# A change to a kernel

A Trainium2 kernel in raw Bass. Each change is traced through the code before it is run; then its result is given, and at the end why.

## The inputs

From the reference program:

~~~python
D_MODEL = 1024
BATCH = 1
SEQ = 256
DEPTH = 2
CTX_LEN = 256
GRID_W = 64
HEAD_DIM = 64
NA_WIDTH = D_MODEL // 2
NA_HEADS = NA_WIDTH // HEAD_DIM
NA_WIN_ROWS = 8
NA_WIN_COLS = 16
NA_QCB = 16
NA_KCB = 32
RW_WIDTH = D_MODEL // 4
RW_HEADS = RW_WIDTH // HEAD_DIM
RW_DECAY_RANK = 64
RW_A_RANK = 64
RW_GATE_RANK = 128
RW_LORA = RW_DECAY_RANK + RW_A_RANK + RW_GATE_RANK
RW_IN = 3 * RW_WIDTH + 2 * RW_LORA
RW_GN_EPS = 64e-5
CV_WIDTH = D_MODEL // 4
CV_CONV_LEN = 31
MIX_WIDTH = NA_WIDTH + RW_WIDTH + CV_WIDTH
IN_WIDTH = 3 * NA_WIDTH + RW_IN + 2 * CV_WIDTH
D_FF = 2816
N_EXPERTS = 8
TOP_K = 2
D_FF_EXPERT = 3584
MOE_BLOCK = 128
N_DENSE_LAYERS = (DEPTH + 1) // 2
N_MOE_LAYERS = DEPTH // 2
RMS_EPS = 1e-6
LN_EPS = 1e-5
D_MIX = D_MODEL
N_Q_HEADS = 8
N_KV_HEADS = 2
GQA_GROUP = N_Q_HEADS // N_KV_HEADS
ATTN_W = N_Q_HEADS * HEAD_DIM
KV_W = N_KV_HEADS * HEAD_DIM
N_SG_HEADS = 4
SG_W = N_SG_HEADS * HEAD_DIM
SG_CHUNK = 128
N_CONV_GROUPS = 4
CONV_K = 3
Q_BLOCK = 128
def setup_inputs(seed=0):
    out = dict(first_inputs(seed))
    for name, value in second_inputs(seed + 1).items():
        if name != "x":
            out[name + "_2"] = value
    return out
def setup_inputs(seed=0):
    import zlib
    import numpy as np
    out = dict(_drawn_inputs(seed))
    spreads = {}
    factors = {'norm1_g': 4.32,
     'na_rpb': 8.0,
     'rw_w2': 3.552,
     'rw_k_k': 3.847,
     'rw_k_a': 3.358,
     'rw_gn_g': 5.64,
     'rw_gn_b': 5.291,
     'cv_dw_b': 4.106,
     'cv_ln_g': 8.0,
     'cv_ln_b': 6.199,
     'norm1_g_2': 3.796,
     'q_norm_g_2': 86.993,
     'k_norm_g_2': 83.574,
     'sg_norm_g_2': 45.24,
     'norm2_g_2': 19.362,
     'norm2_g': 3.282,
     'sg_b_2': 4.489}
    for name, (base, spread) in spreads.items():
        noise = np.random.default_rng([zlib.crc32(name.encode()), seed]).standard_normal(out[name].shape)
        drawn = base * np.exp(spread * noise) if base else spread * noise
        out[name] = jnp.asarray(drawn.astype(out[name].dtype))
    for name, factor in factors.items():
        out[name] = (out[name] * factor).astype(out[name].dtype)
    return out
~~~

## The kernel

This version passes the check below. Parts that the changes do not touch are left out, as marked.

~~~python
from contextlib import ExitStack
import numpy as np
import concourse.bass as bass
from concourse import mybir
F32 = mybir.dt.float32
F32R = mybir.dt.float32r
ACT = mybir.ActivationFunctionType
ALU = mybir.AluOpType
AX = mybir.AxisListType
P = 128
D = 1024
KT = D // P
CTX, LAT = 256, 256
T = CTX + LAT
# ... lines 15 to 19 left out
D_FF, D_FFE, N_EXP = 2816, 3584, 8
# ... lines 21 to 24 left out
CH = 64
# ... lines 26 to 46 left out
P2_COLS = _at
CON = {}
_at = 0
for _name, _n in [("mean_d", 128), ("head_sum", 128), ("ident", 128), ("eye64", 64), ("mask_zr", 512),
# ... lines 51 to 57 stand in the diff
EPS_RMS, EPS_LN, EPS_GN, EPS_KK = 0, 1, 2, 3
def constants():
    c = np.zeros((P, CON_COLS), np.float32)
    def put(name, a):
        lo, hi = CON[name]
        c[:a.shape[0], lo:hi] = a
    p = np.arange(P)
    put("mean_d", np.full((P, P), 1.0 / D))
    put("head_sum", (p[:, None] // DH == p[None, :] // DH) * 1.0)
    put("ident", np.eye(P))
    put("eye64", (p[:, None] % CH == np.arange(CH)[None, :]) * 1.0)
    row = (p % CH)[:, None]
    col = np.arange(CH)[None, :]
# ... lines 71 to 74 left out
    put("mask_zr", np.concatenate([np.concatenate(x, 1) for x in
                                   [(fwd_st, fwd_in)] * 2 + [(bwd_st, bwd_in)] * 2], 1))
    put("mask_dt", np.concatenate(two(fwd_st * same, bwd_st * same), 1))
    put("mask_d", np.concatenate(two(bwd_st * same, fwd_st * same), 1))
    put("mask_l", np.concatenate(two(bwd_st * (1 - same), fwd_st * (1 - same)), 1))
    put("not_first", np.tile((np.arange(T) % CH != 0) * 1.0, (P, 1)))
    f = p % DH
    axis, half, freq = f // 32, (f % 32) // 16, f % 16
    inv = (1.0 / (10000.0 ** (np.arange(16, dtype=np.float32) * np.float32(2.0) / np.float32(32)))).astype(np.float32)
    tok = np.arange(LAT)
    pos = np.where(axis[:, None] == 0, tok[None, :] // 64, tok[None, :] % 64).astype(np.float32)
    ang = pos * inv[freq][:, None]
    put("cos", np.cos(ang).astype(np.float32))
    put("sin", (np.sin(ang) * np.where(half == 0, -1.0, 1.0)[:, None]).astype(np.float32))
    partner = np.where(half == 0, p + 16, p - 16)
    put("swap", (p[:, None] == partner[None, :]) * 1.0)
    qc, kc = (p % 64)[:, None], np.arange(64)[None, :]
    ws = np.clip(qc - 8, 0, 48)
    inside = (kc >= ws) & (kc < ws + 16)
    put("win", inside * 1.0)
    put("out_win", np.where(inside, 0.0, NEG))
    put("sel", np.concatenate([(p[0:8, None] == e) * np.ones((1, P)) for e in range(4)], 1))
    lo, _ = CON["eps"]
    for at, v in ((EPS_RMS, 1e-6), (EPS_LN, 1e-5), (EPS_GN, 64e-5), (EPS_KK, 1e-12)):
        c[:, lo + at] = v
# ... lines 100 to 105 stand in the diff
    return c
class Steps:
    def __init__(self, signal, names):
        self.s, self.names, self.i = signal, names, 0
        self.h = signal.h
    def one(self, name):
        assert self.names[self.i] == name, (self.names[self.i], name)
        self.i += 1
        return self.s.one()
    def at(self, name):
        return self.s.at(self.names.index(name) + 1)
# ... lines 117 to 119 left out
    def one(self, times=1):
        self.m += times
        return 1
    def at(self, k):
        return max(self.n + k, 0) if isinstance(k, int) else k + self.n
def build(nc, parts, xt_in, ct_in, con_in, par1_in, par2_in, lora_in, gate2_in, router_in, bias_in,
# ... lines 126 to 129 left out
    def S(name):
        if name not in sems:
            sems[name] = Signal(ctx.enter_context(nc.semaphore(name)))
        return sems[name]
# ... lines 134 to 143 left out
    passes = ctx.enter_context(nc.sbuf_tensor("passes", [P, 1], mybir.dt.int32))
    ct = sb("condition_buf", KT * 32)
    arena = sb("arena", ARENA)
    banks = ctx.enter_context(nc.psum_tensor("banks", [P, 8 * 512], F32))
# ... lines 148 to 152 left out
    v3 = lambda a, n: a.rearrange("p (a b) -> p a b", a=n)
    xT, hT, mixT = (v3(b[:, :], KT) for b in (x_buf, h_buf, mix_buf))
    bank = lambda i: banks[:, i * 512:(i + 1) * 512]
    C = lambda name: con[:, CON[name][0]:CON[name][1]]
# ... lines 157 to 163 left out
        def __init__(self, at=0, buf=None, size=ARENA):
            self.at, self.buf, self.size = at, buf or arena, size
        def take(self, cols, n=None):
            a = self.buf[:, self.at:self.at + cols]
            self.at += cols
            assert self.at <= self.size, self.at
            return v3(a, n) if n else a
# ... lines 171 to 177 left out
    stream = {"put": 0, "got": 0, "skew": 0, "ahead": 0}
    phase = {"n": 0}
    def end_phase():
        phase["n"] += 1
        met = S("phase_met")
        goal = 4 * phase["n"]
# ... lines 184 to 201 left out
    def load_parts(sp, count):
        for _ in range(count):
            n = stream["put"]
            if n >= RING:
                sp.wait_ge(used.h, n - RING + 1)
            sp.dma_start(slots[:, n % RING, :], parts[n - stream["skew"], :, :]).then_inc(loaded[n % RING].h, 16)
            stream["put"] += 1
    def load_looped(sp, trips):
        n0 = stream["put"]
        with sp.Fori(0, trips) as i:
            for j in range(RING):
                n = n0 + j
                sp.wait_ge(used.h, i * RING + (n - RING + 1))
                sp.dma_start(slots[:, n % RING, :], parts[bass.ds(i * RING + (n - stream["skew"]), 1), :, :]
                             .rearrange("a p n -> p (a n)")).then_inc(loaded[n % RING].h, 16)
        stream["put"] += trips * RING
# ... lines 218 to 222 left out
    def split_high(act, high, n, m, i=None, times=1):
# ... lines 224 to 229 left out
        act.activation(high[:, m % depth, :], slots[:, n % RING, :], ACT.Copy).then_inc(w_high.h, w_high.one(times))
    def split_low(dve, high, n, m, i=None, times=1):
        goal = m + 1 - stream["ahead"]
        dve.wait_ge(w_high.h, w_high.at(goal) if i is None else w_high.at(i * RING + goal))
        dve.tensor_tensor(low_slots[:, n % RING, :], slots[:, n % RING, :], high[:, m % high.shape[1], :].bitcast(F32),
                          ALU.subtract).then_inc(w_low.h, w_low.one(times))
# ... lines 236 to 240 left out
    class Ahead:
# ... lines 242 to 244 left out
        def split_high(self, act):
            for j in range(self.count):
# ... lines 247 to 250 left out
                act.activation(self.high[:, j, :], slots[:, n % RING, :], ACT.Copy).then_inc(w_high.h, w_high.one())
        def split_low(self, dve):
            for j in range(self.count):
                n = self.first + j
                dve.wait_ge(w_high.h, w_high.at(self.here + j + 1))
                dve.tensor_tensor(low_slots[:, n % RING, :], slots[:, n % RING, :], self.high[:, j, :].bitcast(F32),
                                  ALU.subtract).then_inc(w_low.h, w_low.one())
    halves_of = {"h": (hT, v3(mix_split[:, :], KT), v3(h_split[:, :], KT)),
# ... lines 259 to 263 left out
    class Squares:
        def __init__(self, cols, at, buf=None):
# ... lines 266 to 277 left out
        def sum(self, pe, k, before=0):
            pe.wait_ge(self.squared.h, self.squared.at(before + k + 1))
# ... lines 280 to 282 left out
    class Normed:
# ... lines 284 to 303 left out
        def high(self, act, k):
            act.wait_ge(self.scaled.h, self.scaled.at(KT * self.nth + k + 1))
            _, high, low = halves_of["h"]
            if self.shift:
                for s in self.streams:
                    c = slice(s * CTX, (s + 1) * CTX)
                    ins = act.activation(high[:, k, c], hT[:, k, c], ACT.Identity, bias=self.shift(k, s))
# ... lines 311 to 452 left out
    def project(tiles, tokens, which, high, after=None):
        ready, free = S("tile_ready"), {"act": S("tile_free_act"), "dve": S("tile_free_dve")}
        first = stream["got"]
# ... lines 456 to 546 left out
    def attention(pairs, q, k, v, scale, k_tile, v_col, at, mod):
# ... lines 548 to 554 left out
        total = lambda i: st[:, i % 2, 4:6]
# ... lines 556 to 607 left out
        def _(dve):
# ... lines 609 to 624 left out
            def normalise(i):
                dve.wait_ge(e_ok.h, e_ok.at(2 * (i + 1)))
                dve.reciprocal(top(i), total(i)).then_inc(ri_ok.h, ri_ok.one())
# ... lines 628 to 714 left out
    def feed_forward(kind, n_units, c0, residual, tokens, behind=None, stat=None, next_high=None, taps=None, last=False):
# ... lines 716 to 820 left out
        def _(act):
            def split(m, i, times):
                if m < 3 * N:
                    split_high(act, high, B + m, m, i, times)
            def body(U, i, times):
# ... lines 826 to 847 left out
                act.activation(hid_high[:, U % 2, :], hid[:, U % 2, :], ACT.Copy).then_inc(hh.h, hh.one(times))
# ... lines 849 to 867 left out
        def _(dve):
            def split(m, i, times):
                if m < 3 * N:
                    split_low(dve, high, B + m, m, i, times)
# ... lines 872 to 876 left out
            def body(U, i, times):
# ... lines 878 to 903 left out
                dve.tensor_tensor(hid_low[:, U % 2, :], hid[:, U % 2, :], hid_high[:, U % 2, :].bitcast(F32),
                                  ALU.subtract).then_inc(ac.h, ac.one(times))
# ... lines 906 to 919 left out
    def wide_feed_forward(normed, residual, stat, next_high):
# ... lines 921 to 946 left out
            def take(m):
                return take_split_part(pe, high, B + m, m)
# ... lines 949 to 1004 left out
        def _(act):
            def split(m):
                if m < n_parts:
                    split_high(act, high, B + m, m)
            def halve(e):
# ... lines 1010 to 1012 left out
                act.activation(h_high[half_at(e)], hid[e % n_hid], ACT.Copy).then_inc(hh.h, hh.one())
            normed.on_act(act)
            split(2)
            for u in range(n_units):
# ... lines 1017 to 1019 left out
                act.activation(sg, banks[:, 2048 * ((u + 1) % 2):2048 * ((u + 1) % 2) + 1024], ACT.Silu).then_inc(si.h, si.one())
# ... lines 1021 to 1042 left out
        def _(dve):
            def split(m):
                if m < n_parts:
                    split_low(dve, high, B + m, m)
            def halve(e):
                dve.wait_ge(hh.h, hh.at(e + 1))
                b = half_at(e)
                dve.tensor_tensor(h_low[b], hid[e % n_hid], h_high[b].bitcast(F32), ALU.subtract).then_inc(hl.h, hl.one())
            def put(m):
                for s in range(2):
                    ins = residual(s)(dve, m, bank(m)[:, s * CTX:(s + 1) * CTX])
                ins.then_inc(added.h, added.one())
# ... lines 1055 to 1087 left out
    def recurrence(l, us, at, taps, mod, mod_done, mod_here):
# ... lines 1089 to 1118 left out
        def _(sp):
            sp.dma_start(lora, lora_in[l, :, :].rearrange("p (d n) -> p d n", d=2)).then_inc(lo_in.h, 16)
            sp.dma_start(g2w, gate2_in[l, :, :].rearrange("p (d n) -> p d n", d=2)).then_inc(lo_in.h, 16)
# ... lines 1122 to 1132 left out
        A_, V_, P_ = Steps(S("rw_act"), an), Steps(S("rw_dve"), vn), Steps(S("rw_pe"), pn)
# ... lines 1134 to 1246 left out
            dve.tensor_copy(back[:, :, :, 0], run[:, :, :, CH - 1]).then_inc(V_.h, V_.one("first"))
# ... lines 1248 to 1288 left out
        take = lambda: gb.take(512, 8)
# ... lines 1290 to 1293 left out
        X = gb.take(512, 2)
# ... lines 1295 to 1332 left out
        P_, V_, A_ = Steps(S("rc_pe"), pn), Steps(S("rc_dve"), vn), Steps(S("rc_act"), an)
# ... lines 1334 to 1346 left out
        def _(pe):
# ... lines 1348 to 1378 left out
            def rhs(s, j):
# ... lines 1380 to 1384 left out
                before = (s, 0) if j else (s - 1, 1)
                if before[0] >= 0 and seen(before[0]) and y_at(*before) == 5:
                    pe.wait_ge(A_.h, A_.at(f"yb{before[1]}_{before[0]}"))
# ... lines 1388 to 1574 left out
        def _(act):
            def out(name, of, g, b, o):
                act.wait_ge(P_.h, P_.at(f"{of}_{g}"))
                act.activation(o, b8(b), ACT.Copy).then_inc(A_.h, A_.one(f"{name}_{g}"))
            def rhs_out(s, j):
                act.wait_ge(P_.h, P_.at(f"rhs{j}_{s}"))
                act.activation(step4(RH), near(5, RHS_U), ACT.Copy).then_inc(A_.h, A_.one(f"rhs{j}_{s}"))
            def blocks_out(s, j):
                act.wait_ge(P_.h, P_.at(f"w{j}_{s}"))
                act.activation(step4(RH), near(5, BLOCKS), ACT.Copy).then_inc(A_.h, A_.one(f"w{j}_{s}"))
            def solved(s, j):
                act.wait_ge(P_.h, P_.at(f"u{j}_{s}"))
                act.activation(step4(UU), near(5, RHS_U), ACT.Copy).then_inc(A_.h, A_.one(f"u{j}_{s}"))
            def y_out(s, j):
# ... lines 1589 to 1591 left out
                for d in range(2):
                    c = CHUNKS[d][2 * s + j]
                    act.activation(Y[:, 2 * d:2 * d + 2, c * CH:(c + 1) * CH], v3(near(y_at(s, j), OUT)[:, d, :], 2),
                                   ACT.Copy).then_inc(A_.h, A_.one(f"y{'ab'[d]}{j}_{s}"))
            def turned_out(name, g, first, at, o):
                act.wait_ge(P_.h, P_.at(f"{name}_{g}"))
                src = by_dir(first, first + 2)[:, :, at:at + 256].rearrange("p d (j x) -> p d j x", j=2)
                act.activation(dirs(o), src, ACT.Copy).then_inc(A_.h, A_.one(f"{name}_{g}"))
# ... lines 1600 to 1654 left out
        def _(dve):
            dve.memset(X[:, :, :], 0.0).then_inc(V_.h, V_.one("x0"))
# ... lines 1657 to 1764 left out
            dve.tensor_tensor(bon[:, :, c0:T], bon[:, :, c0:T], bonus[1][:, :, c0:T], ALU.add).then_inc(bnV.h, bnV.one("add"))
        end_phase()
        return Y, gg, bon
    def norm_project(l, sums, cols, gate, next_high_buf):
# ... lines 1769 to 1781 left out
        first = stream["got"]
        ready, added, stat = S("tile_ready"), S("x_residual"), Squares(cols, 0)
        ahead = Ahead(next_high_buf, n_parts, n_parts) if next_high_buf is not None else None
        P_ = Steps(S("gn_pe"), [f"m{q}" for q in order] + ["v0", "v2", "e0", "v1", "e2", "v3", "e1", "e3"])
        A_ = Steps(S("gn_act"), ["s0", "s2", "r0", "s1", "r2", "s3", "r1", "r3"])
        V_ = Steps(S("gn_dve"), ["d0", "d2", "d1", "d3", "i0", "i2", "g0", "b0", "add0", "i1", "g2", "b2", "o0",
# ... lines 1788 to 1791 left out
        def _(sp):
            load_parts(sp, n_parts)
# ... lines 1794 to 1862 left out
        def _(act):
            def row_high(k):
                if k in (4, 5):
                    act.wait_ge(V_.h, V_.at(f"o{k - 4}"))
                act.activation(x_high[:, k, lo:hi], mixT[:, k, lo:hi], ACT.Copy).then_inc(t_high.h, t_high.one())
# ... lines 1868 to 1902 left out
        def _(dve):
            def own():
                dve.wait_ge(V_.s.h, V_.s.m)
            def row_low(k):
                dve.wait_ge(t_high.h, t_high.at(rows.index(k) + 1))
                dve.tensor_tensor(x_low[:, k, lo:hi], mixT[:, k, lo:hi], x_high[:, k, lo:hi].bitcast(F32), ALU.subtract)\
# ... lines 1909 to 1927 left out
            def put(hp):
                own()
                dve.tensor_tensor(mixT[:, 4 + hp, lo:hi], dv[:, hp, :], dv[:, 2 + hp, :], ALU.add).then_inc(V_.h, V_.one(f"o{hp}"))
# ... lines 1931 to 1948 left out
            put(0)
# ... lines 1950 to 1957 left out
            put(1)
# ... lines 1959 to 1975 left out
        stream["ahead"] = AHEAD if ahead else 0
        return stat
    def experts(l, normed):
        a = Arena()
# ... lines 1980 to 2021 stand in the diff
            for k in range(KT):
# ... lines 2023 to 2028 stand in the diff
            act.activation(st[3], st[2], ACT.Exp).then_inc(A_.h, A_.one("e"))
            act.wait_ge(P_.h, P_.at("t1"))
            act.activation(tok_high[:, 1, :], banks[:, 4 * 512:6 * 512], ACT.Copy).then_inc(A_.h, A_.one("t1"))
        @block.vector
        def _(dve):
            wide = lambda s: s.broadcast_to((P, 2, N_EXP))
            it = iota.rearrange("p (o e) -> p o e", o=1).broadcast_to((P, 2, N_EXP))
            normed.invert(dve)
# ... lines 2037 to 2043 stand in the diff
                dve.wait_ge(V_.h, V_.s.m)
                dve.tensor_tensor(v, src, wide(st[i]), ALU.is_equal).then_inc(V_.h, V_.one(f"v{i}"))
                dve.wait_ge(V_.h, V_.s.m)
                dve.scalar_tensor_tensor(v, v, -100.0, it, ALU.mult, ALU.add).then_inc(V_.h, V_.one(f"w{i}"))
                dve.wait_ge(V_.h, V_.s.m)
                dve.tensor_reduce(st[4 + i], v, AX.X, ALU.min).then_inc(V_.h, V_.one(f"x{i}"))
                dve.wait_ge(V_.h, V_.s.m)
                dve.tensor_tensor(o, v, wide(st[4 + i]), ALU.is_equal).then_inc(V_.h, V_.one(f"o{i}"))
            pick(0, lg, v1, o1)
            dve.wait_ge(V_.h, V_.s.m)
            dve.scalar_tensor_tensor(l2, o1, NEG, lg, ALU.mult, ALU.add).then_inc(V_.h, V_.one("l2"))
            pick(1, l2, v2, o2)
            dve.wait_ge(V_.h, V_.s.m)
            dve.tensor_tensor(st[2], st[1], st[0], ALU.subtract).then_inc(V_.h, V_.one("dif"))
            dve.tensor_tensor(sel, o1, o2, ALU.add).then_inc(V_.h, V_.one("sel"))
            dve.wait_ge(A_.h, A_.at("e"))
            dve.tensor_scalar(st[6], st[3], 1.0, None, ALU.add).then_inc(V_.h, V_.one("one"))
            dve.wait_ge(V_.h, V_.s.m)
            dve.reciprocal(st[6], st[6]).then_inc(V_.h, V_.one("inv"))
            dve.wait_ge(V_.h, V_.s.m)
            dve.tensor_tensor(st[7], st[3], st[6], ALU.mult).then_inc(V_.h, V_.one("g2"))
            dve.wait_ge(V_.h, V_.s.m)
            dve.tensor_tensor(v1, o1, wide(st[6]), ALU.mult).then_inc(V_.h, V_.one("s0"))
            dve.tensor_tensor(v2, o2, wide(st[7]), ALU.mult).then_inc(V_.h, V_.one("s1"))
# ... lines 2068 to 2082 stand in the diff
                                  tok_high[:, tt, :].bitcast(F32), ALU.subtract).then_inc(V_.h, V_.one(f"tok{tt}"))
        end_phase()
        a = Arena(at)
        sg, hid = a.take(2 * 256, 2), a.take(2 * 256, 2)
        pair_cols = KT * 2 * P
        xg_high = [v3(b, KT) for b in (a.take_split(pair_cols), mix_split[:, 0:pair_cols])]
        xg_low = [v3(b, KT) for b in (a.take_split(pair_cols), mix_split[:, pair_cols:2 * pair_cols])]
        hid_high, hid_low = (a.take_split(2 * 256, 2) for _ in range(2))
# ... lines 2091 to 2106 left out
        N, n_units = N_EXP * FFE_UNITS, FFE_UNITS
        base = stream["put"] - stream["skew"]
# ... lines 2109 to 2114 left out
        def passes_of(eng):
            return eng.value_load(passes[0:1, 0:1], min_val=1, max_val=2)
# ... lines 2117 to 2120 left out
        def _(pool):
            with pool.Fori(0, passes_of(pool)) as p:
                def choose(j):
                    if j >= 2:
                        pool.wait_ge(gathered.h, 2 * (j - 1))
                    for e in (2 * j, 2 * j + 1):
                        for tt in range(2):
                            ins = pool.tensor_scalar(pick_[j % 2][:, tt, (e % 2) * P:(e % 2 + 1) * P], C("slot"),
                                                     key[:, tt, e:e + 1], None, ALU.is_equal)
                    ins.then_inc(picked.h, 1)
                    for e in (2 * j, 2 * j + 1):
                        if e >= 2:
                            pool.wait_ge(turned.h, e - 1)
                        for tt in range(2):
                            ins = pool.tensor_scalar(send[e % 2][:, tt, :], C("slot"), key[:, tt, e:e + 1], None, ALU.is_equal)
                        ins.then_inc(sends.h, 1)
                for j in range(N_EXP // 2):
                    choose(j)
                pool.wait_ge(met.h, 4)
                for s in work + [met]:
                    pool.sem_clear(s.h)
# ... lines 2142 to 2148 stand in the diff
                    if wait_for is not None:
                        sp.wait_ge(x_used.h, wait_for)
                    src = parts[base + n, :, :] if i is None else \
                        parts[bass.ds(i * RING + (base + n), 1), :, :].rearrange("a p n -> p (a n)")
                    sp.dma_start(slots[:, n % RING, :], src).then_inc(x_loaded[n % RING].h, 16)
                for n in range(2):
                    load(n)
                for e in range(N_EXP):
# ... lines 2157 to 2159 left out
                    with sp.Fori(0, trips) as i:
                        for n in range(n0 + 3 * opening, n0 + 3 * opening + 6):
                            load(n, i, i * RING + (n - RING + 1))
                    for n in range(n0 + 3 * (n_units - 1), n0 + 3 * n_units - (2 if e == N_EXP - 1 else 0)):
                        load(n, None, n - RING + 1)
                leave(sp, p)
# ... lines 2166 to 2174 left out
        def _(pe):
            with pe.Fori(0, passes_of(pe)) as p:
                def take(n, i):
                    pe.wait_ge(wl_ok.h, i * RING + (n + 1))
                    return high[:, n % 3, :], low_slots[:, n % RING, :]
# ... lines 2180 to 2194 left out
                def turn(U, i):
                    e, u = divmod(U, n_units)
                    pe.wait_ge(tcop.h, e + 1 if u < 4 else min(e + 2, N_EXP))
# ... lines 2198 to 2217 left out
                def gather(j, r, first_bank):
                    pe.wait_ge(picked.h, j + 1)
                    for k in range(KT // 2):
                        for tt in range(2):
                            for g, x in enumerate((tok_high, tok_low)):
                                kk = r * (KT // 2) + k
                                mm = pe.matmul(bank(first_bank + k // 2)[:, (k % 2) * 2 * P:(k % 2 + 1) * 2 * P],
                                               x[:, tt, kk * P:(kk + 1) * P], pick_[j % 2][:, tt, :],
                                               start=tt == 0 and g == 0, stop=tt == 1 and g == 1)
                    mm.then_inc(gathered.h, 1)
                def turn_send(e):
                    pe.wait_ge(sends.h, e + 1)
                    for tt in range(2):
                        pe.transpose(turn_bank(0)[:, tt * P:(tt + 1) * P], send[e % 2][:, tt, :], C("ident"))
                    for tt in range(2):
                        mm = pe.matmul(turn_bank(0)[:, LAT:LAT + 1], send[e % 2][:, tt, :], gate[:, tt, e:e + 1],
                                       start=tt == 0, stop=tt == 1)
                    mm.then_inc(turned.h, 1)
                def scatter(e, groups):
# ... lines 2237 to 2239 left out
                    if not groups[0] and e + 3 <= N_EXP:
# ... lines 2241 to 2264 left out
                def own_part(e, u):
                    if u < 2 and e:
                        scatter(e - 1, range(2 * u, 2 * u + 2))
                    if u == 2 and e + 1 < N_EXP:
                        turn_send(e + 1)
                    if u == 2 and e + 2 < N_EXP:
                        pe.wait_ge(added.h, 4 * e) if e else pe.wait_ge(xcop.h, 2)
                        gather(e // 2 + 1, e % 2, 6)
                for e in range(N_EXP):
                    over_units(pe, e, body, own_part)
                scatter(N_EXP - 1, range(4))
                leave(pe, p)
        @block.scalar
        def _(act):
            with act.Fori(0, passes_of(act)) as p:
                def split(m, i):
                    if m < 3 * N:
                        act.wait_ge(x_loaded[m % RING].h, i * 16 + 16 * (m // RING + 1))
                        if m >= 3:
                            act.wait_ge(x_used.h, i * RING + (m - 2))
                        act.activation(high[:, m % 3, :], slots[:, m % RING, :], ACT.Copy).then_inc(wh_ok.h, 1)
                def gathered_out(j, r, first_bank):
                    act.wait_ge(gathered.h, 2 * j + r + 1)
                    act.activation(xg_high[j % 2][:, r * 4:r * 4 + 4, :].rearrange("p k s -> p (k s)"),
                                   banks[:, first_bank * 512:(first_bank + 2) * 512], ACT.Copy).then_inc(xh_ok.h, 1)
                def sent_out(e):
                    act.wait_ge(turned.h, e + 1)
                    act.activation(slot_gate[e % 2], turn_bank(0)[:, LAT:LAT + 1], ACT.Copy)
                    act.activation(sent[e % 2], turn_bank(0)[:, 0:LAT], ACT.Copy).then_inc(tcop.h, 1)
                def sums_out(e):
# ... lines 2295 to 2298 left out
                    act.activation(y_high, banks[:, 4 * 512:6 * 512], ACT.Identity, scale=slot_gate[e % 2]).then_inc(summed.h, 1)
                def body(U, i, times):
# ... lines 2301 to 2303 left out
                    split(3 * U + 3, i)
# ... lines 2305 to 2308 left out
                    split(3 * U + 4, i)
                    act.wait_ge(ht.h, i * 2 + (U + 1))
                    act.activation(hid_high[:, U % 2, :], turn_bank(U)[:, 0:256], ACT.Copy).then_inc(hh.h, 1)
                    split(3 * U + 5, i)
                def next_out(e):
                    if e + 1 < N_EXP:
                        sent_out(e + 1)
                    if e + 2 < N_EXP:
# ... lines 2317 to 2327 stand in the diff
                leave(act, p)
        @block.vector
        def _(dve):
            keyed = S("key_moved")
            with dve.Fori(0, passes_of(dve)) as p:
# ... lines 2333 to 2342 left out
                def split(m, i):
                    if m < 3 * N:
                        dve.wait_ge(wh_ok.h, i * RING + (m + 1))
                        dve.tensor_tensor(low_slots[:, m % RING, :], slots[:, m % RING, :], high[:, m % 3, :].bitcast(F32),
                                          ALU.subtract).then_inc(wl_ok.h, 1)
                def gathered_low(j, r, first_bank):
                    dve.wait_ge(xh_ok.h, 2 * j + r + 1)
                    dve.tensor_tensor(xg_low[j % 2][:, r * 4:r * 4 + 4, :].rearrange("p k s -> p (k s)"),
                                      banks[:, first_bank * 512:(first_bank + 2) * 512],
                                      xg_high[j % 2][:, r * 4:r * 4 + 4, :].rearrange("p k s -> p (k s)").bitcast(F32),
                                      ALU.subtract).then_inc(xcop.h, 1)
                def sums_low(e):
# ... lines 2355 to 2364 stand in the diff
                    split(3 * U + 3, i)
                    if U and U % n_units == 0 and times == 1:
                        sums_low(U // n_units - 1)
                    if U % n_units == 3 and times == 1 and U // n_units + 2 < N_EXP:
                        gathered_low(U // n_units // 2 + 1, U // n_units % 2, 6)
                    split(3 * U + 4, i)
                    dve.wait_ge(hh.h, i * 2 + (U + 1))
                    dve.tensor_tensor(hid_low[:, U % 2, :], turn_bank(U)[:, 0:256], hid_high[:, U % 2, :].bitcast(F32),
                                      ALU.subtract).then_inc(ac.h, 1)
                    split(3 * U + 5, i)
# ... lines 2375 to 2377 left out
                for e in range(N_EXP):
                    over_units(dve, e, body, own_part)
                sums_low(N_EXP - 1)
                add(N_EXP - 1, range(4))
                dve.tensor_scalar(key, key, float(P), None, ALU.subtract).then_inc(picked.h, 1)
# ... lines 2383 to 2386 left out
        def _(sp):
            sp.wait_ge(S("phase_met").h, 4 * phase["n"])
    mixer_high = Arena(16384).take_split(HIGHS * PART, HIGHS)
    def mixer_inputs(l, tokens):
        ctx_out = l < DEPTH - 1
        first = 0 if ctx_out else CTX
# ... lines 2393 to 2397 left out
        at = a.at
# ... lines 2399 to 2410 left out
        def _(act):
            act.dma_start(bias, bias_in[l, :, :].rearrange("p (q k) -> p q k", k=LAT)).then_inc(b_in.h, 16)
            for t in range(len(tiles)):
                bk = bank(t % 8)
                act.wait_ge(*tile_done(t))
                if t < 4:
                    act.activation(q[:, t, first:T], bk[:, 0:T - first], ACT.Copy, scale=DH ** -0.5).then_inc(free["act"].h, free["act"].one())
                elif t < 8:
                    act.activation(k[:, t - 4, :], bk, ACT.Copy).then_inc(free["act"].h, free["act"].one())
                elif t < 16:
                    p, tok = divmod(t - 8, 4)
                    act.activation(v[:, tok, p * UNIT:(p + 1) * UNIT], bk[:, 0:UNIT], ACT.Copy).then_inc(free["act"].h, free["act"].one())
                elif t < 26:
                    act.activation(us[:, t - 16, :], bk, ACT.Copy, scale=scal[l][:, 32 + t - 16:33 + t - 16]).then_inc(own_part.h, own_part.one())
# ... lines 2425 to 2474 left out
    def second_mixers(l, tokens, close):
# ... lines 2476 to 2485 left out
        top, below, total = (lambda i: st[:, i % 2, 0:2]), (lambda i: st[:, i % 2, 2:4]), (lambda i: st[:, i % 2, 4:6])
# ... lines 2487 to 2489 left out
        first, n_parts, n_tiles = stream["got"], 8, 17
# ... lines 2491 to 2517 left out
        def _(sp):
            load_parts(sp, n_parts)
# ... lines 2520 to 2649 left out
        def _(act):
# ... lines 2651 to 2655 left out
            def tile_out(t):
# ... lines 2657 to 2668 left out
                act.activation(o, b[:, P if t in (5, 6) else 0:LAT], ACT.Copy).then_inc(copied.h, copied.one())
# ... lines 2670 to 2672 left out
            def exp(i):
# ... lines 2674 to 2676 left out
                for h in range(2):
                    act.activation(pr[:, i % 2, h, :], score_bank(i, h)[:, 0:LAT], ACT.Exp, bias=below(i)[:, h:h + 1],
                                   scale=DH ** -0.5, accum_out=total(i)[:, h:h + 1]).then_inc(e_ok.h, e_ok.one())
# ... lines 2680 to 2686 left out
            def row_high(*rows):
                for k in rows:
                    done, i = (w_ok, k) if k < 4 else (g_out, k - 4) if k < 6 else (c_out, k - 6)
                    act.wait_ge(done.h, done.at(i + 1))
                    act.activation(row_highs[:, k, 0:CTX], mixT[:, k, 0:CTX], ACT.Copy).then_inc(r_high.h, r_high.one())
# ... lines 2692 to 2701 left out
            for i in range(N + 2):
                if i < N:
                    exp(i)
                if i == 0:
                    act.wait_ge(g_turned.h, g_turned.at(1))
                    act.activation(vnt.rearrange("p c n -> p (c n)"), bank(5), ACT.Copy).then_inc(g_copied.h, g_copied.one())
# ... lines 2708 to 2713 left out
                if i == 7:
                    act.wait_ge(loaded[next_part % RING].h, 16 * (next_part // RING + 1))
                    act.wait_ge(used.h, first + 7)
                    act.activation(high[:, 0, :], slots[:, next_part % RING, :], ACT.Copy).then_inc(w_high.h, w_high.one())
# ... lines 2718 to 2721 left out
        def _(dve):
# ... lines 2723 to 2750 left out
            def tops(i):
# ... lines 2752 to 2755 left out
                for h in range(2):
                    dve.tensor_reduce(top(i)[:, h:h + 1], score_bank(i, h)[:, 0:LAT], AX.X, ALU.max).then_inc(mm_ok.h, mm_ok.one())
                dve.wait_ge(mm_ok.h, mm_ok.at(2 * (i + 1)))
                dve.tensor_scalar(below(i), top(i), -DH ** -0.5, None, ALU.mult).then_inc(m_ok.h, m_ok.one())
            def normalise(i):
                dve.wait_ge(e_ok.h, e_ok.at(2 * (i + 1)))
                dve.reciprocal(top(i), total(i)).then_inc(ri_ok.h, ri_ok.one())
# ... lines 2763 to 2794 left out
            for i in range(N + 5):
# ... lines 2796 to 2830 left out
                if i == 11:
# ... lines 2832 to 2836 left out
                    dve.tensor_tensor(low_slots[:, next_part % RING, :], slots[:, next_part % RING, :],
                                      high[:, 0, :].bitcast(F32), ALU.subtract).then_inc(w_low.h, w_low.one())
# ... lines 2839 to 2845 left out
    def _(sp):
        sp.dma_start(con[:, :], con_in[:, :]).then_inc(ready.h, 16)
        sp.dma_start(x_buf[:, :], xt_in[:, :]).then_inc(x_loaded.h, 16)
# ... lines 2849 to 2858 left out
    def gated(l_gate, s):
        def put(dve, m, acc):
            cols = xT[:, m, s * CTX:(s + 1) * CTX]
            if l_gate:
                ins = dve.scalar_tensor_tensor(cols, acc, modc(l_gate - 1, 40 + m, s), cols, ALU.mult, ALU.add)
            else:
                ins = dve.tensor_tensor(cols, acc, cols, ALU.add)
            return ins
        return put
    both_gain = scal[0][:, 0:KT]
    closing = hT[:, KT - 1, 0:CTX]
# ... lines 2870 to 2956 left out
    assert stream["put"] == stream["got"]
    ctx.close()
    return stream["got"] - stream["skew"]
def cols_of(w):
    n = w.shape[1] // UNIT
    return w.reshape(KT, P, n, UNIT).transpose(2, 1, 0, 3).reshape(n, P, PART)
def pairs_of(gate, up):
    n = gate.shape[1] // UNIT
    both = np.stack([gate.reshape(2, KT // 2, P, n, UNIT), up.reshape(2, KT // 2, P, n, UNIT)], 4)
    both = both.transpose(3, 0, 2, 1, 4, 5).reshape(n, 2, P, PART)
    return list(both[:, 0]), list(both[:, 1])
def rows_of(w):
    n = w.shape[0] // UNIT
    return w.reshape(n, 2, P, D).transpose(0, 2, 1, 3).reshape(n, P, PART)
def wide_parts(gate, up, down):
    n = down.shape[0] // P
    rows = down.reshape(n, P, 2, 512).transpose(2, 0, 1, 3).reshape(n // 2, 4, P, 512).transpose(0, 2, 1, 3)
    return [p for pair in zip(gate, up) for p in pair] + list(rows.reshape(n // 2, P, PART))
# ... lines 2975 to 2980 left out
def columns(v):
    return np.asarray(v).reshape(-1, P).T
def kernel(**i):
# ... lines 2984 to 2989 left out
    for l in range(DEPTH):
# ... lines 2991 to 2998 left out
        else:
            j = l // 2
            pairs = [pairs_of(i["moe_w_gate"][j, e], i["moe_w_up"][j, e]) for e in range(N_EXP)]
            parts += ff_parts([p for e in range(N_EXP) for p in pairs[e][0]], [p for e in range(N_EXP) for p in pairs[e][1]],
                              [p for e in range(N_EXP) for p in rows_of(i["moe_w_down"][j, e])])
# ... lines 3004 to 3013 left out
    xt = np.concatenate([i["ctx"][0], i["x"][0]], 0).T.reshape(KT, P, T).transpose(1, 0, 2).reshape(P, KT * T)
    ct = np.zeros((P, KT, 32), np.float32)
    ct[:, :, 0:2] = np.stack([i["c_ctx"], i["c"][0]], 1).reshape(KT, P, 2).transpose(1, 0, 2)
    ct = ct.reshape(P, KT * 32)
    par1, par2, lora, gate2, bias = [], [], [], [], []
    qr, qc = np.arange(LAT) // 64, np.arange(LAT) % 64
# ... lines 3020 to 3022 left out
    for l in range(DEPTH):
# ... lines 3024 to 3028 left out
        par2.append(np.concatenate([columns(v) for v in (i["norm1_g_2"][l], i["norm2_g_2"][l], q_g, k_g, i["sg_norm_g_2"][l],
                                                         i["conv_w_2"][l], i["ffn_conv_w_2"][l])], 1))
        lora.append(np.concatenate([i["rw_w2"][l], i["rw_a2"][l]], 1).transpose(1, 0, 2).reshape(P, 512))
        gate2.append(i["rw_g2"][l].transpose(1, 0, 2).reshape(P, 512))
# ... lines 3033 to 3039 stand in the diff
        "lora": np.stack(lora), "gate2": np.stack(gate2), "router": router, "bias": np.stack(bias), "sgw": sgw,
        "sgb": i["sg_b_2"],
    }
    nc = bacc.Bacc("TRN2", target_bir_lowering=False, num_devices=1)
# ... lines 3044 to 3050 left out
    return got.reshape(P, KT, LAT).transpose(2, 1, 0).reshape(1, LAT, D)
~~~

## The check

Each version is built for the chip and then run in the instruction-level simulator with its race detector on. The run must end, and the outputs must be finite and agree with the reference within bounds. A version can fail by a data race, a semaphore race, a deadlock, NaN or inf, wrong values, a read of memory that it has not written, or a refusal by the build. The simulator fills memory that was never written with NaN and refuses most reads of bytes that still belong to an earlier tile.

## Change 1, to the kernel above

~~~diff
--- before.py
+++ after.py
@@ -51,7 +51,7 @@
                   ("mask_d", 256), ("mask_l", 256), ("mask_dt", 256), ("not_first", 512), ("swap", 128),
                   ("cos", 256), ("sin", 256), ("win", 64), ("out_win", 64), ("sel", 512),
                   ("eps", 8), ("iota", 8), ("mean_cv", 128), ("ones", 128),
-                  ("before", 128), ("slot", 128), ("fold", 4)]:
+                  ("before", 128), ("slot", 128), ("fold", 4), ("fold8", 8)]:
     CON[_name] = (_at, _at + _n)
     _at += _n
 CON_COLS = _at
@@ -100,6 +100,7 @@
     put("ones", np.ones((P, P)))
     put("before", (p[:, None] < p[None, :]) * 1.0)
     put("fold", ((p[:, None] // 64 == np.arange(4)[None, :] // 2) & (p[:, None] % 32 == np.arange(4)[None, :] % 2)) * 1.0)
+    put("fold8", (p[:, None] % 32 == np.arange(8)[None, :]) * 1.0)
     put("slot", np.tile(np.arange(P) * 1.0, (P, 1)))
     put("mean_cv", np.full((P, P), 1.0 / 256))
     put("iota", np.tile(np.arange(8.0), (P, 1)))
@@ -1980,42 +1981,47 @@
         key, gate = a.take(2 * N_EXP, 2), a.take(2 * N_EXP, 2)
         tok_high, tok_low = a.take_split(2 * D, 2), a.take_split(2 * D, 2)
         at = a.at
-        rt = a.take(KT * N_EXP, KT)
+        rt, lrows = a.take(KT * 32, KT), a.take(LAT)
         W = lambda: a.take(2 * N_EXP, 2)
         lg, v1, o1, v2, o2, l2, sel = (W() for _ in range(7))
         st = [a.take(2, 2) for _ in range(8)]
-        cnt = a.take(2)
+        cnt, first, total = a.take(2), a.take(N_EXP), a.take(N_EXP)
         rin, shifted = S("router_loaded"), S("norm_shifted")
         @block.scalar
         def _(act):
-            act.dma_start(rt, router_in[:, :].rearrange("p (k e) -> p k e", e=N_EXP)).then_inc(rin.h, 16)
+            act.dma_start(rt, router_in[:, :].rearrange("p (k e) -> p k e", e=32)).then_inc(rin.h, 16)
         V_ = Steps(S("route_dve"), ["lg"] + [f"{x}0" for x in ("m", "v", "w", "x", "o")] + ["l2"] +
                    [f"{x}1" for x in ("m", "v", "w", "x", "o")] + ["dif", "sel", "one", "inv", "g2", "s0", "s1", "s2",
-                                                                 "key0", "key1", "cnt0", "cnt1", "passes", "tok0", "tok1"])
-        A_ = Steps(S("route_act"), ["t0", "e", "t1"])
-        P_ = Steps(S("route_pe"), ["lg", "t0", "t1", "pos"])
+                                                                 "first", "total", "before0", "cnt0", "before1", "cnt1",
+                                                                 "passes", "key0", "key1", "tok0", "tok1"])
+        A_ = Steps(S("route_act"), ["lr", "t0", "e", "t1"])
+        P_ = Steps(S("route_pe"), ["lr", "t0", "lg", "t1", "pos"])
         iota = con[:, CON["iota"][0]:CON["iota"][1]]
         @block.tensor
         def _(pe):
             pe.wait_ge(rin.h, 16)
-            for k in range(KT):
-                pe.wait_ge(shifted.h, shifted.at(k + 1))
-                for tt in range(2):
-                    mm = pe.matmul(bank(6 + tt)[:, 0:8], hT[:, k, CTX + tt * P:CTX + (tt + 1) * P], rt[:, k, :],
-                                   start=k == 0, stop=k == KT - 1)
-            mm.then_inc(P_.h, P_.one("lg"))
+            for r in range(2):
+                pe.wait_ge(shifted.h, shifted.at(4 * r + 4))
+                for j in range(4):
+                    k = 4 * r + j
+                    mm = pe.matmul(bank(6)[32 * j:32 * j + 32, 0:LAT], rt[:, k, :], hT[:, k, CTX:T],
+                                   start=r == 0, stop=r == 1, tile_position=(0, 32 * j))
+            mm.then_inc(P_.h, P_.one("lr"))
             for tt in range(2):
+                if tt:
+                    pe.wait_ge(A_.h, A_.at("lr"))
+                    for i in range(2):
+                        mm = pe.matmul(bank(7)[:, 8 * i:8 * i + 8], lrows[:, i * P:(i + 1) * P], C("fold8"), start=True, stop=True)
+                    mm.then_inc(P_.h, P_.one("lg"))
                 for k in range(KT):
                     b = 2 + 2 * tt + k // 4
                     mm = pe.transpose(bank(b)[:, (k % 4) * P:(k % 4 + 1) * P], hT[:, k, CTX + tt * P:CTX + (tt + 1) * P],
                                       C("ident"))
                 mm.then_inc(P_.h, P_.one(f"t{tt}"))
             pe.wait_ge(V_.h, V_.at("sel"))
-            pe.matmul(bank(1)[:, 0:8], C("before"), sel[:, 0, :], start=True, stop=True)
-            pe.matmul(bank(1)[:, 8:16], C("ones"), sel[:, 0, :], start=True, stop=False)
-            pe.matmul(bank(1)[:, 8:16], C("before"), sel[:, 1, :], start=False, stop=True)
-            pe.matmul(bank(1)[:, 16:24], C("ones"), sel[:, 0, :], start=True, stop=False)
-            pe.matmul(bank(1)[:, 16:24], C("ones"), sel[:, 1, :], start=False, stop=True).then_inc(P_.h, P_.one("pos"))
+            pe.matmul(bank(1)[:, 0:16], C("ones"), sel.rearrange("p t e -> p (t e)"), start=True, stop=True)
+            pe.matmul(bank(0)[:, 0:16], C("before"), sel.rearrange("p t e -> p (t e)"), start=True, stop=True)\
+                .then_inc(P_.h, P_.one("pos"))
         @block.scalar
         def _(act):
             normed.take_root(act)
@@ -2023,6 +2029,8 @@
                 act.wait_ge(normed.scaled.h, normed.scaled.at(k + 1))
                 y = hT[:, k, CTX:T]
                 act.activation(y, y, ACT.Identity, bias=normed.shift(k, 1)).then_inc(shifted.h, shifted.one())
+            act.wait_ge(P_.h, P_.at("lr"))
+            act.activation(lrows, bank(6)[:, 0:LAT], ACT.Copy).then_inc(A_.h, A_.one("lr"))
             act.wait_ge(P_.h, P_.at("t0"))
             act.activation(tok_high[:, 0, :], banks[:, 2 * 512:4 * 512], ACT.Copy).then_inc(A_.h, A_.one("t0"))
             act.wait_ge(V_.h, V_.at("dif"))
@@ -2037,7 +2045,7 @@
             for k in range(KT):
                 normed.scale(dve, k, hT)
             dve.wait_ge(P_.h, P_.at("lg"))
-            dve.tensor_copy(lg, v3(banks[:, 6 * 512:8 * 512], 2)[:, :, 0:8]).then_inc(V_.h, V_.one("lg"))
+            dve.tensor_copy(lg, v3(bank(7)[:, 0:16], 2)).then_inc(V_.h, V_.one("lg"))
             def pick(i, src, v, o):
                 dve.wait_ge(V_.h, V_.s.m)
                 dve.tensor_reduce(st[i], src, AX.X, ALU.max).then_inc(V_.h, V_.one(f"m{i}"))
@@ -2068,15 +2076,20 @@
             dve.wait_ge(V_.h, V_.s.m)
             dve.tensor_tensor(gate, v1, v2, ALU.add).then_inc(V_.h, V_.one("s2"))
             dve.wait_ge(P_.h, P_.at("pos"))
-            dve.scalar_tensor_tensor(key, v3(bank(1)[:, 0:16], 2), 1.0, sel, ALU.add, ALU.mult)\
-                .then_inc(V_.h, V_.one("key0"))
+            dve.tensor_copy(first, bank(1)[:, 0:8]).then_inc(V_.h, V_.one("first"))
             dve.wait_ge(V_.h, V_.s.m)
-            dve.tensor_scalar(key, key, 1.0, None, ALU.subtract).then_inc(V_.h, V_.one("key1"))
-            dve.tensor_reduce(cnt[:, 0:1], bank(1)[:, 16:24], AX.X, ALU.max).then_inc(V_.h, V_.one("cnt0"))
-            dve.wait_ge(V_.h, V_.s.m)
+            dve.tensor_tensor(total, bank(1)[:, 8:16], first, ALU.add).then_inc(V_.h, V_.one("total"))
+            dve.tensor_copy(key[:, 0, :], bank(0)[:, 0:8]).then_inc(V_.h, V_.one("before0"))
+            dve.wait_ge(V_.h, V_.at("total"))
+            dve.tensor_reduce(cnt[:, 0:1], total, AX.X, ALU.max).then_inc(V_.h, V_.one("cnt0"))
+            dve.tensor_tensor(key[:, 1, :], bank(0)[:, 8:16], first, ALU.add).then_inc(V_.h, V_.one("before1"))
+            dve.wait_ge(V_.h, V_.at("cnt0"))
             dve.tensor_scalar(cnt[:, 1:2], cnt[:, 0:1], P + 0.5, 1.0, ALU.is_gt, ALU.add).then_inc(V_.h, V_.one("cnt1"))
             dve.wait_ge(V_.h, V_.s.m)
             dve.tensor_copy(passes[:, :], cnt[:, 1:2]).then_inc(V_.h, V_.one("passes"))
+            dve.scalar_tensor_tensor(key, key, 1.0, sel, ALU.add, ALU.mult).then_inc(V_.h, V_.one("key0"))
+            dve.wait_ge(V_.h, V_.s.m)
+            dve.tensor_scalar(key, key, 1.0, None, ALU.subtract).then_inc(V_.h, V_.one("key1"))
             for tt in range(2):
                 dve.wait_ge(A_.h, A_.at(f"t{tt}"))
                 dve.tensor_tensor(tok_low[:, tt, :], banks[:, (2 + 2 * tt) * 512:(4 + 2 * tt) * 512],
@@ -2142,7 +2155,7 @@
                 pool.drain().then_inc(go.h, 1)
         @block.sync
         def _(sp):
-            sp.wait_ge(S("phase_met").h, 4 * phase["n"])
+            sp.wait_ge(V_.h, V_.at("passes"))
             sp.wait_ge(used.h, stream["put"])
             with sp.Fori(0, passes_of(sp)) as p:
                 def load(n, i=None, wait_for=None):
@@ -2317,11 +2330,12 @@
                         gathered_out(e // 2 + 1, e % 2, 6)
                 def own_part(e, u):
                     pass
+                for m in range(2):
+                    split(m, 0)
                 gathered_out(0, 0, 4)
                 gathered_out(0, 1, 6)
                 sent_out(0)
-                for m in range(3):
-                    split(m, 0)
+                split(2, 0)
                 for e in range(N_EXP):
                     over_units(act, e, body, own_part)
                 sums_out(N_EXP - 1)
@@ -2355,10 +2369,11 @@
                     dve.wait_ge(summed.h, e + 1)
                     dve.scalar_tensor_tensor(y_low, banks[:, 4 * 512:6 * 512], slot_gate[e % 2], y_high.bitcast(F32),
                                              ALU.mult, ALU.subtract).then_inc(sum_low.h, 1)
+                for m in range(2):
+                    split(m, 0)
                 gathered_low(0, 0, 4)
                 gathered_low(0, 1, 6)
-                for m in range(3):
-                    split(m, 0)
+                split(2, 0)
                 def body(U, i, times):
                     dve.wait_ge(si.h, i * 2 + (U + 1))
                     dve.tensor_tensor(hid[:, U % 2, :], pair_bank(U)[:, 256:512], sg[:, U % 2, :], ALU.mult).then_inc(hp.h, 1)
@@ -3033,7 +3048,9 @@
         b = i["na_rpb"][l][:, r_at, np.clip(c_at, 0, 30)]
         b = np.where(near, b, np.float32(0))
         bias.append(b.reshape(NA_H, 2, P, LAT).transpose(2, 1, 0, 3).reshape(P, -1))
-    router = i["moe_router"][0].reshape(KT, P, N_EXP).transpose(1, 0, 2).reshape(P, KT * N_EXP)
+    router = np.zeros((P, KT, 32), np.float32)
+    router[:, :, 0:N_EXP] = i["moe_router"][0].reshape(KT, P, N_EXP).transpose(1, 0, 2)
+    router = router.reshape(P, KT * 32)
     sgw = i["sg_w_2"].transpose(0, 3, 1, 2).reshape(DEPTH, P, 4 * P)
     arrays = {
         "parts": np.stack(parts), "xt": xt, "ct": ct, "con": constants(), "par1": np.stack(par1), "par2": np.stack(par2),
~~~

### Trace

1. The diff, hunk by hunk.
 - CON gains `fold8`, 8 columns.
 - `constants()` fills it with `p % 32 == e`.
 - Router phase buffers: `rt` goes from 64 to 256 columns, with new `lrows` (256), `first` and `total`. Step names are reordered.
 - Router matmul: column tiles in bank 6, folded into bank 7. Positions go to banks 1 and 0.
 - ACT: new copy "lr".
 - DVE: `lg` now comes from bank 7.
 - DVE: new chain first/total/before/cnt/passes/key.
 - SP: the wait on `phase_met` becomes `sp.wait_ge(V_.h, V_.at("passes"))`.
 - ACT and DVE: `split(0)` and `split(1)` move ahead of the gathers.
 - Host: router padded to 32 columns per k.

2. Does the new router product give the logits? For r=0, j=0..3, k=0..3 writes `bank(6)[32*j:32*j+32, 0:LAT]` with start. For r=1, k=4..7 adds into the same quadrants with stop. The Trainium skill's PSUM page says `first_mm` clears a bank only on the quadrants written, so the four open groups stay separate. Each output starts at partition 32j, which matches `tile_position=(0, 32 * j)`. Row 32j+e holds expert e's partial over k=j and k=4+j; rows e≥8 are zero from the padding. `lrows[:, i*P:(i+1)*P]` as stationary against `fold8` sums the rows with p%32==e, giving [128 tokens, 8]. The value is right, and all 128 partitions of bank 6 are written before ACT reads them.

3. Router ordering. PE waits `shifted` 4, then 8, before reading hT. "lr" is attached to the last matmul, which is k=7. ACT waits `P_.at("lr")`, copies, and increments A "lr". PE does t0, waits A "lr", runs the two folds ("lg"), then t1. The P_ list lr, t0, lg, t1, pos matches that issue order, and A_ lr, t0, e, t1 matches ACT's. Could these two engines wait on each other? ACT's t0 copy needs only PE's t0, and PE issues t0 before its wait on "lr". No cycle. The two fold groups each start and stop before the next, so clearing bits in bank 7 harms nothing. DVE reads bank 7 after P "lg", and nothing later in the printed PE block writes it.

4. Positions. `ones` against sel (16 columns) fills bank 1 and `before` fills bank 0; "pos" sits on the second, and PE matmuls complete in program order. Is bank 0 free? PE waits on "sel", which follows "lg", which follows all eight shifts, so ACT's root and DVE's scales are behind it. DVE then sets first = count of tile 0 and total = tile 1 + first. The maximum of total goes to cnt, and key1 = before1 + first. That equals the former ones(tile 0) + before(tile 1).

5. DVE's own waits. total follows a wait for first. cnt0 waits `V_.at("total")` and before1 needs only first, already waited for. cnt1 waits "cnt0". The wait with `V_.s.m` before passes covers cnt1 and therefore before0 and before1, so key0 reads finished bytes. key1 waits through key0. Names are consumed in list order, so the assertion in `one` holds. Each two-input instruction has only one PSUM tensor. These `at` calls run inside the routing phase.

6. Hoisted splits. ACT `split(0)` and `split(1)` need `x_loaded[0]` and `x_loaded[1]`, which SP loads at once under `for n in range(2)`. `m >= 3` is false, so there is no `x_used` wait. DVE waits wh_ok 1 and 2, which these supply. `split(2)` stays after the gathers on both engines, so wh_ok order is still 0, 1, 2. Neither gather waits on a split. No cycle from this move.

7. SP's early start: are the slots free? `sp.wait_ge(used.h, stream["put"])` remains, so every earlier part has been consumed by PE. `passes` is written by the instruction carrying "passes", so the bytes would be ordered for `value_load`, provided the wait is for that increment. What number is the wait for?

8. `Steps.at` returns `self.s.at(index + 1)`, and `Signal.at` returns `n + k`. The text stands after the `end_phase()` that closes routing. Has `n` moved by then? Printed `one` changes only `m`; printed `S` returns an existing Signal untouched; `Steps.__init__` touches neither. Yet names recur across phases: `tile_ready` is fetched in both `project` and `norm_project`, and `w_high` serves several phases. In `split_low` the goal is `m + 1 - stream["ahead"]` through `at`, a count local to the phase and shifted for splits done in the phase before; `max(self.n + k, 0)` admits a negative local count. Such counts only work if `n` is rebased to the running total, or the semaphore cleared, between phases. The rebasing line is left out; the phase boundary, whose body at lines 184 to 201 is not printed, is the place the usage points to.

9. Concrete numbers under that rebasing. The list holds lg, five "0" steps, l2, five "1" steps, then dif, sel, one, inv, g2, s0, s1, s2, making 20. first=21, total=22, before0=23, cnt0=24, before1=25, cnt1=26, passes=27, key0=28, key1=29, tok0=30, tok1=31. While routing is traced, n=b and DVE ends at b+31. After the boundary n=b+31, so SP waits for b+31+27=b+58. No printed instruction increments `route_dve` after tok1; the expert phase uses raw counts on other semaphores. SP therefore stops for ever at its first instruction of the phase. If the boundary cleared semaphores instead, the wanted increment could be gone before SP's wait sees it.

10. What follows: SP issues none of the expert loads, so `x_loaded[0]` never reaches 16. ACT stops in `split(0)`, now first on its queue; DVE stops on wh_ok 1, PE on its copies and Pool on `met`. The replaced wait, `4 * phase["n"]`, was an absolute count and immune to rebasing. Could `V_.at` be evaluated earlier? It is an argument inside the SP function, which follows `end_phase()` in the text.

11. Remaining places. The router array `[P, KT*32]` matches the DMA's `e=32` rearrangement. Arena growth is about 464 columns in a region that a later `Arena(at)` reuses; the value of `ARENA`, the limit that `take` asserts, is left out.

12. Weighing: arithmetic, ordering and operands of the new routing close. The one fault met is SP's relative count taken after the phase boundary, certain on every schedule if `n` is rebased there; reuse of names requires that, or a clear of the semaphores, somewhere between phases. The forecast is a hang, with residual doubt because the rebasing line is not printed.

Verdict before the run: it deadlocks (chance of passing: 30 in 100).

### Result

The version deadlocked.

~~~text
DeadlockException: Deadlock detected!
simulate(): machine quiescent with 36 timeline(s) still parked — deadlock:
  core 0 I-12744: parked on SemWait { wait: SyncWait { sync_type: semaphore, id: 191, ant_name: Some("x_turned"), wait_mode: sem_ge_imm, wait_value: Some(2), wait_reg: None }, receive_overhead_ns: 35 }
  core 0 I-12801: parked on SemWait { wait: SyncWait { sync_type: semaphore, id: 176, ant_name: Some("route_dve"), wait_mode: sem_ge_imm, wait_value: Some(58), wait_reg: None }, receive_overhead_ns: 0 }
  core 0 I-13711: parked on SemWait { wait: SyncWait { sync_type: semaphore, id: 197, ant_name: Some("x_weight_low"), wait_mode: sem_ge_imm, wait_value: Some(1), wait_reg: None }, receive_overhead_ns: 12 }
[cut]
~~~

## Trying a fix

Steps 8 and 9 found this fault: `route_dve` wants 58, which is 31 + 27 with b = 0. Routing only reaches 31. `V_.at("passes")` must be evaluated before `end_phase()`, where it gives 27, and only the number carried to SP.

~~~diff
--- before.py
+++ after.py
@@ -2095,4 +2095,5 @@
                 dve.tensor_tensor(tok_low[:, tt, :], banks[:, (2 + 2 * tt) * 512:(4 + 2 * tt) * 512],
                                   tok_high[:, tt, :].bitcast(F32), ALU.subtract).then_inc(V_.h, V_.one(f"tok{tt}"))
+        passes_at = V_.at("passes")
         end_phase()
         a = Arena(at)
@@ -2156,5 +2157,5 @@
         @block.sync
         def _(sp):
-            sp.wait_ge(V_.h, V_.at("passes"))
+            sp.wait_ge(V_.h, passes_at)
             sp.wait_ge(used.h, stream["put"])
             with sp.Fori(0, passes_of(sp)) as p:
~~~

SP now waits for 27, the increment on the copy that writes `passes`; DVE's later increments follow it in order, so they do not race with the wait. `used.h` still guards the slots. The remaining risk is that SP enters the expert loop before the phase ends, which may expose a conflict in left-out lines, or a wrong value that the hang hid. The routing traced clean, so a pass is likely. Chance of passing: 84 in 100.

The patched version passed the check.

The run confirms that SP now gets past its wait and that the check passes; the patched version was not run on a chip. The patch cures the fault: 27 is the count reached when `passes` is written. It gives up nothing of the change, since SP still need not wait for the phase boundary. No other printed line calls a routing `at` after `end_phase()`. The hoisted splits and the new router product were not tested alone, so neither is proven by itself.

## Why change 1 failed

The deciding rule comes from the code: `at(k)` adds `k` to the semaphore's base `n`, so a count that is not shifted for a move of the base means the intended increment only on the side of `end_phase()` on which that increment was issued. Before the change, SP waited for `4 * phase["n"]` on `phase_met`, a raw count untouched by the base. A chip would hang as well, since nothing printed takes the semaphore as far as the rebased count.

The trace in hindsight. The forecast of a deadlock was right, and steps 8 and 9 decided it. Step 8 inferred the rebasing from usage, its line being left out; the wait value in the message and the passing run of the patched version bear it out.

Step 10 has Pool waiting "on `met`". As far as the message shows, that is false: `choose(1)` waits for `turned` at e - 1 = 2 when e = 3, before `met`, and this fits the parked wait on `x_turned`. Its "PE on its copies" is loose: the parked wait on `x_weight_low` fits PE's `take`, which waits for DVE's subtraction in `split`.

The trace named no second fault, and the patched version's run showed none.

To carry over. When a wait on an earlier phase's semaphore is added, check whether its count is relative to a base that the phase boundary moves, and either evaluate the helper with the base it had when the increments were issued, or shift the count by what the base has moved.
